# A change to a kernel

A Trainium2 kernel in Tile. Each change is traced through the code before it is run; then its result is given, and at the end why.

## The inputs

From the reference program:

~~~python
D_MODEL = 1024
BATCH = 1
SEQ = 256
DEPTH = 1
CHUNK = 64
SSM_INNER = 1024
SSM_HEAD_DIM = 64
SSM_HEADS = SSM_INNER // SSM_HEAD_DIM
SSM_GROUPS = 2
SSM_STATE = 128
SSM_CONV = 4
SSM_CONV_DIM = SSM_INNER + 2 * SSM_GROUPS * SSM_STATE
LRU_WIDTH = 1024
LRU_BLOCKS = 16
LRU_BLOCK = LRU_WIDTH // LRU_BLOCKS
LRU_CONV = 4
LRU_C = 8.0
FFN_DIM = 3072
FFN_CONV = 3
N_BRANCHES = 2
RMS_EPS = 1e-6
IN_SPLITS = (
    SSM_INNER,
    SSM_INNER + SSM_CONV_DIM,
    SSM_INNER + SSM_CONV_DIM + SSM_HEADS,
    SSM_INNER + SSM_CONV_DIM + SSM_HEADS + LRU_WIDTH,
    SSM_INNER + SSM_CONV_DIM + SSM_HEADS + 2 * LRU_WIDTH,
)
N_IN = SSM_INNER + SSM_CONV_DIM + SSM_HEADS + 2 * LRU_WIDTH + N_BRANCHES * D_MODEL
N_BRANCH = 4
BRANCH_W = D_MODEL // 2
DN_HEADS = 4
DN_DK = BRANCH_W // DN_HEADS
DN_DV = BRANCH_W // DN_HEADS
DN_CHUNK = 64
CONV_W = 4
GM_GROUPS = 4
GM_CH = BRANCH_W // GM_GROUPS
GM_CHUNK = 128
SW_HEADS = 8
SW_KV_HEADS = 2
SW_HD = BRANCH_W // SW_HEADS
def setup_inputs(seed=0):
    out = dict(first_inputs(seed))
    for name, value in second_inputs(seed + 1).items():
        if name != "x":
            out[name + "_2"] = value
    return out
def setup_inputs(seed=0):
    import zlib
    import numpy as np
    out = dict(_drawn_inputs(seed))
    spreads = {}
    factors = {'lru_br': 27.634,
     'lru_bi': 8.0,
     'gate_b': 7.344,
     'ffn_conv_b': 2.719,
     'norm_mem_2': 8.0,
     'gm_norm_2': 15.675,
     'sinks_2': 42.408,
     'a_log_2': 4.158,
     'dt_bias_2': 3.186,
     'dn_norm_2': 8.0,
     'spatial_b_2': 8.0}
    for name, (base, spread) in spreads.items():
        noise = np.random.default_rng([zlib.crc32(name.encode()), seed]).standard_normal(out[name].shape)
        drawn = base * np.exp(spread * noise) if base else spread * noise
        out[name] = __import__('jax').numpy.asarray(drawn.astype(out[name].dtype))
    for name, factor in factors.items():
        out[name] = (out[name] * factor).astype(out[name].dtype)
    return out
~~~

## The kernel

This version passes the check below. Parts that the changes do not touch are left out, as marked.

~~~python
from contextlib import ExitStack
import concourse.bass as bass
import concourse.tile as tile
from concourse import mybir
from concourse._compat import with_exitstack
from concourse.masks import make_identity
F32 = mybir.dt.float32
F32R = mybir.dt.float32r
AF = mybir.ActivationFunctionType
ALU = mybir.AluOpType
AX = mybir.AxisListType
P = 128
S = 256
D = 1024
NT = D // P
HW = 1024
EPS = 1e-6
NEG = -float(2.0**100)
NTP = 5
COLS = (
    ("mix_pre_norm", 8),
    ("ssm_conv_w", 48),
# ... lines 23 to 34 left out
    ("norm_pre_2", 8),
    ("norm_mem_2", 8),
    ("conv_w_2", 48),
    ("dn_norm_2", 1),
    ("gm_norm_2", 4),
)
COL = {}
NCOL = 0
# ... lines 43 to 45 left out
ROWS = (
# ... lines 47 to 53 left out
ROW = {}
NROW = 0
# ... lines 56 to 58 left out
class Weights:
    def __init__(self, tc, pool, chunks, raw_bufs, bufs):
        self.tc, self.nc, self.pool = tc, tc.nc, pool
        self.halves = [c[h] for c in chunks for h in range(2)]
        self.raw_bufs, self.bufs = raw_bufs, bufs
        self.nd = self.ns = self.i = 0
        self.raw, self.hl = {}, {}
        self.behind = None
        self.first = False
    def load(self, n):
        n = min(n, len(self.halves))
        while self.nd < n:
            j = self.nd
            raw = self.pool.tile([P, HW], F32, tag="wraw", name=f"wraw{j}", bufs=self.raw_bufs)
            self.nc.sync.dma_start(raw, self.halves[j])
            self.raw[j] = raw
            self.nd += 1
    def split(self, n):
        if self.first:
            with self.tc.high_priority():
                return self._split(n)
        if self.behind is None:
            return self._split(n)
        a, b = self.behind
        self.behind = None
        with self.tc.issue_after(a.ins), self.tc.issue_after(b.ins):
            self._split(n)
    def _split(self, n):
        nc = self.nc
        n = min(n, len(self.halves))
        while self.ns < n:
            j = self.ns
            self.load(j + self.raw_bufs)
            raw = self.raw.pop(j)
            hi = self.pool.tile([P, HW], F32R, tag="whi", name=f"whi{j}", bufs=self.bufs)
            lo = self.pool.tile([P, HW], F32R, tag="wlo", name=f"wlo{j}", bufs=self.bufs)
            nc.scalar.copy(hi, raw)
            nc.vector.tensor_tensor(out=lo, in0=raw, in1=hi.bitcast(F32), op=ALU.subtract)
            self.hl[j] = (hi, lo)
            self.ns += 1
    def next(self, kt=8):
        i = self.i
        self.i += 1
        self.split(2 * i + self.bufs)
        views = ([], [])
        for j in (2 * i, 2 * i + 1):
            for out, t in zip(views, self.hl.pop(j)):
                v = t.rearrange("p (k c) -> p k c", k=kt // 2)
                out += [v[:, k, :] for k in range(kt // 2)]
        return views
class Weave:
    def __init__(self, per_tick):
        self.tick, self.per_tick = 0, per_tick
        self.sides, self.events = {}, {}
    def event(self, name):
        self.events[name] = self.tick
    def add(self, name, gen):
        self.sides[name] = [gen, 0]
    def ready(self, w):
        if isinstance(w, tuple):
            return w[0] in self.events and self.tick >= self.events[w[0]] + w[1]
        return self.tick >= w
    def step(self, name):
        side = self.sides[name]
        try:
            w = next(side[0])
        except StopIteration:
            del self.sides[name]
            return
        side[1] = w if isinstance(w, tuple) else self.tick + w
    def join(self, name):
        while name in self.sides:
            w = self.sides[name][1]
            assert not isinstance(w, tuple) or w[0] in self.events, (name, w)
            self.step(name)
    def run(self, main):
        for w in main:
            if w is not None:
                self.join(w)
                continue
            self.tick += 1
            n = 0
            for name in list(self.sides):
                if n < self.per_tick and name in self.sides and self.ready(self.sides[name][1]):
                    self.step(name)
                    n += 1
@with_exitstack
def two_blocks_kernel(
    ctx: ExitStack,
    tc: tile.TileContext,
    x: bass.AP,
    mem: bass.AP,
    pcol: bass.AP,
    prow: bass.AP,
# ... lines 153 to 169 left out
):
    nc = tc.nc
    cp = ctx.enter_context(tc.tile_pool(name="cp", bufs=1))
    wp = ctx.enter_context(tc.tile_pool(name="wp", bufs=1))
    big = ctx.enter_context(tc.tile_pool(name="big", bufs=1))
    tp = ctx.enter_context(tc.tile_pool(name="tp", bufs=2))
    sm = ctx.enter_context(tc.tile_pool(name="sm", bufs=2))
    pp = ctx.enter_context(tc.tile_pool(name="pp", bufs=4, space=bass.MemoryType.PSUM))
    pm = ctx.enter_context(tc.tile_pool(name="pm", bufs=4, space=bass.MemoryType.PSUM))
    def bank(name):
        return pm.tile([P, 512], F32, tag="pm", name=name)
    def pbank(name):
        return pp.tile([P, 512], F32, tag="pp", name=name)
    def act8(tag, name, dt=F32, n=NT):
        return big.tile([P, n, S], dt, tag=tag, name=name)
    def tmp(name, n=512, tag="t", bufs=NTP):
        return tp.tile([P, n], F32, tag=tag, bufs=bufs, name=name)
    def v2(ap):
        return ap.rearrange("p (j t) -> p j t", j=2)
    def v4(ap):
        return ap.rearrange("p (h c) -> p h c", h=4)
# ... lines 191 to 204 left out
    W = Weights(tc, wp, chunks, 3, 5)
    X = big.tile([P, 2, D], F32, tag="X", name="X")
    nc.sync.dma_start(X[:, 0, :], x[0:P, :])
    nc.scalar.dma_start(X[:, 1, :], x[P : 2 * P, :])
    pc = cp.tile([P, NCOL], F32, name="pc")
    nc.sync.dma_start(pc, pcol)
    W.load(2)
    wsmall = cp.tile([P, 8, 24], F32, name="wsmall")
    nc.sync.dma_start(wsmall, wsm.rearrange("p (k c) -> p k c", k=8))
    W.load(3)
    pr = cp.tile([P, NROW], F32, name="pr")
    nc.sync.dma_start(pr, prow)
    def col(name, i):
        c = COL[name] + i
        return pc[:, c : c + 1]
    def row(name):
        r = ROW[name]
        return pr[:, r : r + dict(ROWS)[name]]
    ident = cp.tile([P, P], F32, name="ident")
    ident2r = cp.tile([P, 2 * P], F32R, name="ident2r")
    identr = ident2r[:, 0:P]
    one = cp.tile([P, P], F32, name="one1")
    triu = cp.tile([P, P], F32, name="triu")
    low2r = cp.tile([P, 2 * P], F32R, name="low2r")
    sel16 = cp.tile([32, 16], F32R, name="sel16")
    sel4 = cp.tile([8, 4], F32R, name="sel4")
    swmr = cp.tile([P, 3 * P], F32R, name="swmr")
    eps1 = cp.tile([P, 1], F32, name="eps1")
    epsq = cp.tile([P, 1], F32, name="epsq")
    warm = cp.tile([P, 1], F32, name="warm")
    def constants():
        nc.vector.memset(eps1, EPS)
        nc.vector.memset(epsq, EPS * 128.0)
        nc.scalar.sqrt(warm, eps1)
        make_identity(nc, ident)
        nc.gpsimd.memset(one, 1.0)
        nc.gpsimd.affine_select(
            out=triu, in_=one, compare_op=ALU.is_ge, fill=0.0, base=0,
            pattern=[[1, P]], channel_multiplier=-1,
        )
        tril = tmp("tril", P)
        nc.gpsimd.affine_select(
            out=tril, in_=one, compare_op=ALU.is_ge, fill=0.0, base=0,
            pattern=[[-1, P]], channel_multiplier=1,
        )
        for i in range(2):
            nc.vector.tensor_copy(ident2r[:, i * P : (i + 1) * P], ident)
        for sel, n in ((sel16, 16), (sel4, 4)):
            nc.vector.tensor_tensor(out=sel, in0=ident[0 : 2 * n, 0:n],
                                    in1=ident[0 : 2 * n, n : 2 * n], op=ALU.add)
        for i in range(2):
            nc.vector.tensor_scalar(low2r[:, i * P : (i + 1) * P], triu, -NEG, NEG,
                                    op0=ALU.mult, op1=ALU.add)
        for i in (0, 2):
            nc.vector.tensor_scalar(swmr[:, i * P : (i + 1) * P], tril, -NEG, NEG,
                                    op0=ALU.mult, op1=ALU.add)
        nc.vector.tensor_scalar(swmr[:, P : 2 * P], tril, NEG, None, op0=ALU.mult)
    def split(hi, lo, src):
        nc.scalar.copy(hi, src)
        nc.vector.tensor_tensor(out=lo, in0=src, in1=hi.bitcast(F32), op=ALU.subtract)
    def small_w(c0, n, nm):
        a = cp.tile([P, 8, 2 * n], F32R, name=f"{nm}a")
        split(a[:, :, 0:n], a[:, :, n : 2 * n], wsmall[:, :, c0 : c0 + n])
        return a
    def small_proj(o, hh, hl, a, n, nm):
        pf = bank(f"{nm}f")
        for k in range(8):
# ... lines 272 to 277 left out
        f = sm.tile([32, S], F32, tag="spf", name=f"{nm}_f", bufs=1)
# ... lines 279 to 281 left out
        for tt in range(2):
# ... lines 283 to 285 left out
        nc.vector.tensor_reduce(
            o, ps[:, 0 : 4 * n].rearrange("p (t a c) -> p t c a", t=2, a=2), axis=AX.X,
            op=ALU.add)
    def rows(o, cat, src, nm, wait):
        n = cat.shape[3]
        split(cat[:, :, 0, :], cat[:, :, 1, :], src)
        yield wait
        pT = bank(nm)
        for tt in range(2):
            nc.tensor.transpose(pT[0 : 2 * n, tt * P : (tt + 1) * P],
                                cat[:, tt].rearrange("p a n -> p (a n)").bitcast(F32), ident)
        nc.vector.tensor_copy(o[:, 0:S], pT[0 : 2 * n, 0:S])
        if o.shape[1] > S:
            nc.vector.tensor_copy(o[:, S : S + P], pT[0 : 2 * n, P:S])
    def softplus(o, v, n, nm):
        ab = sm.tile([P, n], F32, tag="spa", name=f"{nm}_ab", bufs=1)
        nc.vector.tensor_scalar(ab, v, -1.0, None, op0=ALU.mult)
        nc.vector.tensor_tensor(out=ab, in0=ab, in1=v, op=ALU.max)
        e = sm.tile([P, n], F32, tag="spe", name=f"{nm}_e", bufs=1)
        nc.scalar.activation(e, ab, AF.Exp, scale=-1.0)
        den = sm.tile([P, n], F32, tag="spd", name=f"{nm}_den", bufs=1)
        nc.vector.tensor_scalar(den, e, 2.0, None, op0=ALU.add)
        nc.vector.reciprocal(den, den)
        nc.vector.tensor_tensor(out=e, in0=e, in1=den, op=ALU.mult)
        s2 = sm.tile([P, n], F32, tag="sps", name=f"{nm}_s2", bufs=1)
        nc.vector.tensor_tensor(out=s2, in0=e, in1=e, op=ALU.mult)
        q = sm.tile([P, n], F32, tag="spq", name=f"{nm}_q", bufs=1)
        nc.vector.tensor_scalar(q, s2, 2.0 / 15.0, None, op0=ALU.mult)
        for c in (13, 11, 9, 7, 5, 3):
            nc.vector.scalar_tensor_tensor(
                q, in0=q, scalar=2.0 / c, in1=s2, op0=ALU.add, op1=ALU.mult)
        nc.vector.scalar_tensor_tensor(q, in0=q, scalar=2.0, in1=e, op0=ALU.add, op1=ALU.mult)
        nc.vector.scalar_tensor_tensor(o, in0=v, scalar=0.0, in1=q, op0=ALU.max, op1=ALU.add)
    def mm3(o, wh, wl, xh, xl, first, last):
        nc.tensor.matmul(o, wh, xh, start=first, stop=False)
        nc.tensor.matmul(o, wh, xl, start=False, stop=False)
        nc.tensor.matmul(o, wl, xh, start=False, stop=last)
    def proj_fm(name, xh, xl, kouter=False):
        wh, wl = W.next()
        if kouter:
            ps = [pbank(f"{name}_{j}")[:, 0:S] for j in range(2)]
            for k in range(8):
                for j in range(2):
                    f = slice(j * P, (j + 1) * P)
                    mm3(ps[j], wh[k][:, f], wl[k][:, f], xh[:, k, :], xl[:, k, :],
                        k == 0, k == 7)
                if k % 2 == 1 and k < 7:
                    yield
            return ps, None
        b = pbank(name)
        ps = [b[:, 0:S], b[:, S : 2 * S]]
        for j in range(2):
            f = slice(j * P, (j + 1) * P)
            for k in range(8):
                mm3(ps[j], wh[k][:, f], wl[k][:, f], xh[:, k, :], xl[:, k, :], k == 0, k == 7)
                if k % 4 == 3 and j + k < 8:
                    yield
        return ps, v2(b)
    def proj_tm(name, xk, nchunk, done, halve=False):
        w2 = (512, S if halve else 512)
        ps = [[(c0, pbank(f"{name}_{tt}{c0}")) for c0 in range(0, 512, w2[tt])]
              for tt in range(2)]
        for c in range(nchunk):
            wh, wl = W.next(4)
            for tt in range(2):
                t = slice(tt * P, (tt + 1) * P)
                for c0, b in ps[tt]:
                    q = slice(c0, c0 + w2[tt])
                    for k in range(4):
                        h, l = xk(4 * c + k)
                        mm3(b[:, 0 : w2[tt]], h[:, t], l[:, t], wh[k][:, q], wl[k][:, q],
                            c == 0 and k == 0, c == nchunk - 1 and k == 3)
                        if k == 1 and w2[tt] == 512:
                            yield
                    if c == nchunk - 1:
                        with tc.high_priority():
                            done(tt, c0, b[:, 0 : w2[tt]])
                    yield
    def rstd(o, ss, scale):
        nc.vector.tensor_tensor(out=o, in0=ss[:, 0:1], in1=ss[:, 1:2], op=ALU.add)
        i = nc.scalar.activation(o, o, AF.Sqrt, bias=eps1, scale=scale)
        nc.vector.reciprocal(o, o)
        return i
    def norm_tm(h, src, nm):
        rs = []
        for i, s in enumerate(src):
            ss = sm.tile([P, 2], F32, tag="nss", name=f"{nm}{i}_ss", bufs=4)
            sq = tmp(f"{nm}{i}_sq0")
            nc.scalar.activation(sq, s[:, 0:512], AF.Square, accum_out=ss[:, 0:1])
            sq = tmp(f"{nm}{i}_sq1")
            nc.vector.scalar_tensor_tensor(
                sq, in0=s[:, 512:1024], scalar=1.0, in1=s[:, 512:1024], op0=ALU.mult,
                op1=ALU.mult, accum_out=ss[:, 1:2])
            rs.append((sm.tile([P, 1], F32, tag="nr", name=f"{nm}{i}_r", bufs=4), ss))
        for (r, ss), s, o in zip(rs, src, h):
            a = rstd(r, ss, 1.0 / D)
            for g in range(2):
                q = slice(g * 512, (g + 1) * 512)
                b = nc.vector.tensor_scalar(o[:, q], s[:, q], r, None, op0=ALU.mult)
        return a, b
    def to_fm(h, hh, hl, wname, nm, wait, each=None):
        banks = [bank(f"{nm}_t{b}") for b in range(4)]
        for tt in range(2):
            for b in range(4):
                for j in range(2):
                    k = 2 * b + j
                    nc.tensor.transpose(banks[b][:, j * S + tt * P : j * S + (tt + 1) * P],
                                        h[:, tt, k * P : (k + 1) * P], ident)
            if tt == 0:
                yield wait
        with tc.high_priority():
            for b in range(4):
                two = [(2 * b + j, banks[b][:, j * S : (j + 1) * S]) for j in range(2)]
                for k, ps in two:
                    nc.scalar.activation(hh[:, k, :], ps, AF.Identity, scale=col(wname, k))
                for k, ps in two:
                    nc.vector.scalar_tensor_tensor(
                        hl[:, k, :], in0=ps, scalar=col(wname, k),
                        in1=hh[:, k, :].bitcast(F32), op0=ALU.mult, op1=ALU.subtract)
                if each:
                    each(b)
    def out_proj(nm, xk, nchunk, i, then):
        wrow = big.tile([P, D], F32, tag="wrow", name=f"{nm}_wrow")
        nc.sync.dma_start(wrow, post[i])
        O = big.tile([P, 2, D], F32, tag="b0", name=f"{nm}_O")
        ss = sm.tile([P, 2, 3], F32, tag="oss", name=f"{nm}_oss", bufs=1)
        nc.scalar.sqrt(warm, eps1)
        for g in range(2):
            def done(tt, c0, ps):
                n = ps.shape[1]
                i = g + c0 // S
                q = slice(g * 512 + c0, g * 512 + c0 + n)
                sq = tmp(f"{nm}_osq{g}{tt}{c0}", n)
                nc.scalar.activation(sq, ps, AF.Square, accum_out=ss[:, tt, i : i + 1])
                nc.vector.tensor_tensor(out=O[:, tt, q], in0=ps, in1=wrow[:, q], op=ALU.mult)
                if i == 1 and n == S:
                    nc.vector.tensor_tensor(out=ss[:, tt, 1:2], in0=ss[:, tt, 0:1],
                                            in1=ss[:, tt, 1:2], op=ALU.add)
                if q.stop == D:
                    r = sm.tile([P, 1], F32, tag="nr", name=f"{nm}_or{tt}", bufs=4)
                    rstd(r, ss[:, tt, i - 1 : i + 1], 1.0 / D)
                    then(tt, O, r)
            yield from proj_tm(f"{nm}{g}", xk, nchunk, done, g == 1)
    def add_residual(tt, O, r):
        for g in range(2):
            q = slice(g * 512, (g + 1) * 512)
            nc.vector.scalar_tensor_tensor(
                X[:, tt, q], in0=O[:, tt, q], scalar=r, in1=X[:, tt, q],
                op0=ALU.mult, op1=ALU.add)
    def rowbc(o, hi, lo, i):
        nc.tensor.matmul(o, hi[:, i : i + 1].to_broadcast([P, P]), identr,
                         start=True, stop=False)
        nc.tensor.matmul(o, lo[:, i : i + 1].to_broadcast([P, P]), identr,
                         start=False, stop=True)
    def conv(outs, ps, wname, tiles, n, taps, bname=None):
        for o, p, i in zip(outs, ps, tiles):
            w = col(wname, (taps - 1) * n + i)
            if bname is None:
                nc.scalar.activation(o, p, AF.Identity, scale=w)
            else:
                nc.scalar.activation(o, p, AF.Identity, scale=w, bias=col(bname, i))
        for o, p, i in zip(outs, ps, tiles):
            for d in range(1, taps):
                nc.vector.scalar_tensor_tensor(
                    o[:, d:S], in0=p[:, 0 : S - d], scalar=col(wname, (taps - 1 - d) * n + i),
                    in1=o[:, d:S], op0=ALU.mult, op1=ALU.add)
    HH = act8("HH", "HH1", F32R)
    HL = act8("HL", "HL1", F32R)
    wv = Weave(1)
    lamc = COL["lru_lambda"]
    nlam = cp.tile([P, 8], F32, name="nlam")
    sp8 = cp.tile([P, 8], F32, name="sp8")
    nsp8 = cp.tile([P, 8], F32, name="nsp8")
    lw = big.tile([P, 2, 8, P], F32, tag="lw", name="lw")
    dtab, baab = [], []
    ea = sm.tile([P, 16], F32, name="ea", bufs=1)
    ea2 = sm.tile([P, 4], F32, name="ea2", bufs=1)
    dt = sm.tile([P, 2, 16], F32, name="dt", bufs=1)
    cs = sm.tile([P, 48], F32, name="cs", bufs=1)
    csc = sm.tile([P, 2, 2, 16], F32R, name="csc", bufs=1)
    csT = sm.tile([32, 384], F32R, name="csT", bufs=1)
    ncs = sm.tile([P, 32], F32, name="ncs", bufs=1)
    ncb = sm.tile([P, 16], F32, name="ncb", bufs=1)
    def side_dt():
# ... lines 470 to 476 left out
        adt = sm.tile([P, 2, 16], F32, name="adt", bufs=1)
# ... lines 478 to 493 left out
    bBC = big.tile([P, 2048], F32, tag="b9", name="bBC")
    BC = bBC[:, 0:1024].rearrange("p (k t) -> p k t", k=4)
    CB = bBC[:, 1024 : 1024 + 768].rearrange("p (g l) -> p g l", g=2)
    XS = act8("b0", "XS")
    XD = big.tile([P, 2, D], F32, tag="b1", name="XD")
    def side_ssd():
# ... lines 500 to 514 left out
        def decay(h):
            pe = bank(f"pe{h}")
            nc.tensor.matmul(pe[:, 0:384], sel16[:, h : h + 1].to_broadcast([32, P]), csT,
                             start=True, stop=False)
            nc.tensor.matmul(pe[:, 0:256], identr, low2r, start=False, stop=True)
            M = tmp(f"M{h}", 384, tag="pt", bufs=4)
            nc.scalar.activation(M[:, 0:128], pe[:, 0:128], AF.Exp, bias=ncs[:, h : h + 1])
            nc.scalar.activation(
                M[:, 128:256], pe[:, 128:256], AF.Exp, bias=ncs[:, 16 + h : 17 + h])
            nc.scalar.activation(M[:, 256:384], pe[:, 256:384], AF.Exp, bias=ncb[:, h : h + 1])
            nc.vector.tensor_tensor(out=M, in0=M, in1=CB[:, h // 8, :], op=ALU.mult)
            Ms[h] = M
        def head(h):
# ... lines 528 to 530 left out
            M = Ms.pop(h)
# ... lines 532 to 567 left out
    XC = act8("b3", "XC")
    RB = act8("b6", "RB")
    IB = act8("b7", "IB")
    GY = act8("b8", "GY")
    YBH = act8("b4", "YBH", F32R)
    LA = act8("b5", "LA")
    yb = {}
    def side_lru():
        yield ("ssd", 0)
        W.first = True
# ... lines 578 to 610 left out
        yield ("ly", 0)
        with tc.issue_after(root.ins):
            for hf in range(2):
                q = slice(4 * hf, 4 * hf + 4)
                nc.scalar.activation(GY[:, q, :], GY[:, q, :], AF.Gelu_apprx_tanh)
        YBL = act8("b5", "YBL", F32R)
        for hf in range(2):
            q = slice(4 * hf, 4 * hf + 4)
            nc.vector.tensor_tensor(out=GY[:, q, :], in0=GY[:, q, :], in1=RB[:, q, :],
                                    op=ALU.mult)
            split(YBH[:, q, :], YBL[:, q, :], GY[:, q, :])
        yb["l"] = YBL
    ya = {}
    def side_gn():
        yield ("ssd", 0)
        yield ("z", 0)
        SZ = ya["sz"]
        sq = tmp("gnsq")
        for g in range(2):
            z = SZ[:, 4 * g : 4 * g + 4, :]
            nc.scalar.activation(z, z, AF.Silu)
        for g in range(2):
            for i in range(4 * g, 4 * g + 4, 2):
                q = slice(i, i + 2)
                nc.vector.tensor_tensor(out=XS[:, q, :], in0=XS[:, q, :], in1=SZ[:, q, :],
                                        op=ALU.mult)
            nc.scalar.square(SZ[:, 4 * g : 4 * g + 4, :], XS[:, 4 * g : 4 * g + 4, :])
            a = SZ[:, 4 * g : 4 * g + 2, :]
            nc.vector.tensor_tensor(out=a, in0=a, in1=SZ[:, 4 * g + 2 : 4 * g + 4, :],
                                    op=ALU.add)
            nc.vector.tensor_tensor(out=sq[:, g * S : (g + 1) * S], in0=SZ[:, 4 * g, :],
                                    in1=SZ[:, 4 * g + 1, :], op=ALU.add)
        yield 8
        pg = bank("pgn")
        for i in range(4):
            nc.tensor.matmul(pg[:, i : i + 1], sq[:, i * P : (i + 1) * P], one[:, 0:1],
                             start=True, stop=True)
        r = sm.tile([P, 4], F32, name="gnr", bufs=1)
        nc.scalar.activation(r, pg[:, 0:4], AF.Sqrt, bias=eps1, scale=1.0 / 512)
        nc.vector.reciprocal(r, r)
        rh = sm.tile([P, 4], F32R, name="gnrh", bufs=1)
        rl = sm.tile([P, 4], F32R, name="gnrl", bufs=1)
        split(rh, rl, r)
        yield ("lru", 26)
        r = bank("pgr")
        for i in range(4):
            rowbc(r[:, i * P : (i + 1) * P], rh, rl, i)
        YAH = act8("b6", "YAH", F32R)
        YAL = act8("b7", "YAL", F32R)
        for i in range(8):
# ... lines 661 to 664 left out
            if i % 2 == 1:
                q = slice(i - 1, i + 1)
                split(YAH[:, q, :], YAL[:, q, :], XS[:, q, :])
        ya["h"], ya["l"] = YAH, YAL
    em = {}
    def side_mem():
        yield ("pa", 0)
        MEM = big.tile([P, 2, D], F32, tag="b1", name="MEM")
        for tt in range(2):
            nc.sync.dma_start(MEM[:, tt, :], mem[tt * P : (tt + 1) * P, :])
        yield 2
        EH = act8("b6", "EH", F32R)
        EL = act8("b7", "EL", F32R)
        m = [MEM[:, tt, :] for tt in range(2)]
        norm_tm(m, m, "mem")
        yield 10
        yield from to_fm(MEM, EH, EL, "norm_mem_2", "mem", 1)
        em["h"], em["l"] = EH, EL
    def side_next(nm, O, hh, hl, wname):
        yield (f"{nm}0", 6)
        yield from to_fm(O[0], hh, hl, wname, nm, (f"{nm}1", 6))
    def residual(nm, hold):
        def then(tt, O, r):
            add_residual(tt, O, r)
            W.behind = norm_tm([O[:, tt, :]], [X[:, tt, :]], f"{nm}{tt}")
            hold[:] = [O]
            wv.event(f"{nm}{tt}")
        return then
    def block1(HH, HL):
        for p in (4, 5, 0, 1, 2, 3):
            ps, _ = yield from proj_fm(f"xbc{p}", HH, HL, p == 4)
            two = (2 * p, 2 * p + 1)
            conv([BC[:, i - 8, :] if p >= 4 else XS[:, i, :] for i in two], ps, "ssm_conv_w",
                 two, 12, 4, "ssm_conv_b")
            dst = BC[:, 2 * p - 8 : 2 * p - 6, :] if p >= 4 else XS[:, 2 * p : 2 * p + 2, :]
            nc.scalar.activation(dst, dst, AF.Silu)
            wv.event("bc" if p == 5 else f"xs{p}")
            yield
        SZ = ya["sz"] = act8("b2", "SZ")
        for p in range(4):
            _, b = yield from proj_fm(f"z{p}", HH, HL)
            nc.scalar.copy(SZ[:, 2 * p : 2 * p + 2, :], b)
            yield
        wv.event("z")
        for p in range(4):
            ps, _ = yield from proj_fm(f"lx{p}", HH, HL)
            two = (2 * p, 2 * p + 1)
            conv([XC[:, i, :] for i in two], ps, "lru_conv_w", two, 8, 4, "lru_conv_b")
            wv.event(f"lx{p}")
            yield
        for p in range(4):
            _, b = yield from proj_fm(f"ly{p}", HH, HL)
            nc.scalar.copy(GY[:, 2 * p : 2 * p + 2, :], b)
            yield
        wv.event("ly")
        G = [act8("b1", "G0"), act8("b9", "G1")]
        for p in range(8):
            ps, _ = yield from proj_fm(f"g{p}", HH, HL)
            for j in range(2):
                i = 2 * p + j
                nc.scalar.activation(G[i // 8][:, i % 8, :], ps[j], AF.Sigmoid,
                                     bias=col("gate_b", i))
            yield
        yield "lru"
        yield "gn"
        W.first = False
        MG = act8("b3", "MG")
        for p in range(4):
            _, b = yield from proj_fm(f"pa{p}", ya["h"], ya["l"])
            q = slice(2 * p, 2 * p + 2)
            nc.vector.tensor_tensor(out=MG[:, q, :], in0=b, in1=G[0][:, q, :], op=ALU.mult)
            yield
        wv.event("pa")
        MH = act8("b8", "MH", F32R)
        ML = act8("b2", "ML", F32R)
        for p in range(4):
            _, b = yield from proj_fm(f"pb{p}", YBH, yb["l"])
            q = slice(2 * p, 2 * p + 2)
            t = v2(tmp(f"mg{p}"))
            nc.vector.tensor_tensor(out=t, in0=b, in1=G[1][:, q, :], op=ALU.mult)
            nc.vector.tensor_tensor(out=t, in0=t, in1=MG[:, q, :], op=ALU.add)
            split(MH[:, q, :], ML[:, q, :], t)
            yield
        O = []
        HH = act8("HH", "HH2", F32R)
        HL = act8("HL", "HL2", F32R)
        wv.add("n2", side_next("n2", O, HH, HL, "ffn_pre_norm"))
        yield from out_proj("o", lambda k: (MH[:, k, :], ML[:, k, :]), 2, 0,
                            residual("n2", O))
        yield "mem"
        bKV.append(big.tile([P, 2, 1024], F32, tag="lw", name="bKV"))
        MK = bKV[0][:, 0].rearrange("p (k t) -> p k t", k=4)
        for p in range(2):
            _, b = yield from proj_fm(f"mk{p}", em["h"], em["l"])
            nc.scalar.copy(MK[:, 2 * p : 2 * p + 2, :], b)
            yield
        yield "n2"
        FH = [act8(f"b{3 + i}", f"FH{i}", F32R) for i in range(3)]
        FL = [act8(f"b{(9, 1, 8)[i]}", f"FL{i}", F32R) for i in range(3)]
        for p in range(12):
            cv = []
            for a in range(2):
                ps, _ = yield from proj_fm(f"fu{a}_{p}", HH, HL, p + a == 0)
                c = v2(tmp(f"fc{a}_{p}"))
                i = 24 * a + 2 * p
                conv([c[:, 0, :], c[:, 1, :]], ps, "ffn_conv_w", (i, i + 1), 48, 3,
                     "ffn_conv_b")
                cv.append(c)
                if a == 0:
                    yield
            nc.scalar.activation(cv[0], cv[0], AF.Gelu_apprx_tanh)
            nc.vector.tensor_tensor(out=cv[0], in0=cv[0], in1=cv[1], op=ALU.mult)
            q = slice(2 * (p % 4), 2 * (p % 4) + 2)
            split(FH[p // 4][:, q, :], FL[p // 4][:, q, :], cv[0])
            yield
        O = []
        HH = act8("HH", "HH3", F32R)
        HL = act8("HL", "HL3", F32R)
        wv.add("n3", side_next("n3", O, HH, HL, "norm_pre_2"))
        yield from out_proj("fd", lambda k: (FH[k // 8][:, k % 8, :], FL[k // 8][:, k % 8, :]),
                            6, 1, residual("n3", O))
        MV = bKV[0][:, 1].rearrange("p (t c) -> p t c", t=2)
        yield from proj_tm("mv", lambda k: (em["h"][:, k, :], em["l"][:, k, :]), 2,
                           lambda tt, _, ps: nc.scalar.copy(MV[:, tt, :], ps))
        yield "n3"
        yield from block2(HH, HL, MK, MV)
    def bc4(ap):
        return ap.unsqueeze(2).to_broadcast([P, 4, P])
    def per4(ap):
        return ap.unsqueeze(1).to_broadcast([P, 4, P])
    def block2(HH, HL, MK, MV):
        lws = big.tile([P, 16, P], F32, tag="b8", name="lws")
# ... lines 797 to 800 left out
        bGS = big.tile([P, 2, 4, S], F32, tag="b0", name="bGS")
        bXV = big.tile([P, 2, 4, S], F32, tag="b2", name="bXV")
        KQ = big.tile([P, 4, 2, S], F32, tag="b3", name="KQ")
        bXY = big.tile([P, 4, 4, P], F32, tag="b4", name="bXY")
        bLA = big.tile([P, 4, 4, P], F32, tag="b5", name="bLA")
        bVO = big.tile([P, 2, 4, S], F32, tag="b6", name="bVO")
        bM = big.tile([P, 2048], F32, tag="b7", name="bM")
        bZ = big.tile([P, 2, 4, S], F32, tag="b9", name="bZ")
        bZ3 = big.tile([P, 4, S], F32, tag="wrow", name="bZ3")
# ... lines 810 to 813 left out
        GU = bGS[:, 0]
        SQ = bGS[:, 1]
        XQ = bXV[:, 0]
        GV = bXV[:, 1].rearrange("p (t a) c -> p t (a c)", t=2)
        VF = bVO[:, 0]
        VT = [v4(bVO[:, 1].rearrange("p h t -> p (h t)")[:, tt * 512 : (tt + 1) * 512])
              for tt in range(2)]
        OT = bVO[:, 0].rearrange("p (c h) (i t) -> p c (h i) t", c=2, i=2)
        QE = v4(bM[:, 0:512])
        KD = v4(bM[:, 512:1024])
        SKV = v2(bM[:, 1024:1536])
        SV = v2(bM[:, 1536:1792])
        Z = [bXV[:, 1], bZ[:, 0], bZ[:, 1], bZ3]
        EE = [bLA[:, 2], bLA[:, 3]]
        LT = [bLA[:, 0], bLA[:, 1]]
        XI = [bXY[:, 0], bXY[:, 1]]
        YI = [bXY[:, 2], bXY[:, 3]]
        ba = sm.tile([P, 2, 8], F32, name="ba", bufs=1)
        beta = sm.tile([P, 2, 4], F32, name="beta", bufs=1)
        gg = sm.tile([P, 2, 4], F32, name="gg", bufs=1)
        gc = sm.tile([P, 12], F32, name="gc", bufs=1)
        kds = sm.tile([P, 4], F32, name="kds", bufs=1)
        e1 = sm.tile([P, 4], F32, name="e1", bufs=1)
        neg1 = sm.tile([P, 4], F32, name="neg1", bufs=1)
        rn = sm.tile([P, 2, 2, 4], F32, name="rn", bufs=1)
        wk = sm.tile([P, 2, 4], F32, name="wk", bufs=1)
        def side_decay():
# ... lines 841 to 856 left out
            gcc = sm.tile([P, 2, 2, 4], F32R, name="gcc", bufs=1)
            gcT = sm.tile([8, S], F32R, name="gcT", bufs=1)
            ngc = sm.tile([P, 8], F32, name="ngc", bufs=1)
# ... lines 860 to 879 left out
        def side_delta():
# ... lines 881 to 940 left out
            def even(ap, l):
                return ap.rearrange("p (b a i) -> p b a i", a=2, i=1 << l)[:, :, 0, :]
            def even4(ap, l):
                return ap.rearrange("p h (b a i) -> p h b a i", a=2, i=1 << l)[:, :, :, 0, :]
            Ts = [None, None]
            for l in range(1, 7):
# ... lines 947 to 964 left out
                for c in range(2):
                    px = bank(f"pix{l}{c}")
                    for h in range(4):
                        T = Ts[c][:, h * 64 : (h + 1) * 64]
# ... lines 969 to 983 left out
            def solve(c):
                ps = bank(f"pvn{c}")
                for h in range(4):
                    nc.tensor.matmul(ps[:, h * P : (h + 1) * P], YI[c][:, h, :], VT[c][:, h, :],
                                     start=True, stop=True)
                nc.vector.tensor_tensor(out=VT[c], in0=v4(ps), in1=bc4(wk[:, c, :]),
                                        op=ALU.mult)
            oss = sm.tile([P, 2, 4], F32, name="oss2", bufs=1)
            def squares(c):
                sq = v4(tmp(f"osq{c}"))
                nc.scalar.square(sq, OT[:, c, :, :])
                nc.vector.tensor_reduce(oss[:, c, :], sq, axis=AX.X, op=ALU.add)
# ... lines 996 to 1041 left out
        def side_spatial():
            yield ("gv", 0)
            for tt in range(2):
                gss = sm.tile([P, 2], F32, tag="gss", name=f"gss{tt}")
# ... lines 1046 to 1049 left out
                r = sm.tile([P, 1], F32, tag="gr", name=f"gr{tt}")
# ... lines 1051 to 1070 left out
        def side_window():
# ... lines 1072 to 1080 left out
            def scores(hd):
# ... lines 1082 to 1089 left out
                mx = sm.tile([P, 2], F32, tag="smx", name=f"smx{hd}")
# ... lines 1091 to 1095 left out
                PB = tmp(f"PB{hd}", 384, tag="pt", bufs=4)
                su = sm.tile([P, 4], F32, tag="ssu", name=f"ssu{hd}")
# ... lines 1098 to 1110 left out
            def turn(hd):
                PB = PBs.pop(hd)
                pt = bank(f"pst{hd}")
                for b in range(3):
                    nc.tensor.transpose(pt[:, b * P : (b + 1) * P], PB[:, b * P : (b + 1) * P],
                                        ident)
                PT = tmp(f"PT{hd}", 384, tag="pt", bufs=4)
                nc.scalar.copy(PT, pt[:, 0:384])
                PTs[hd] = PT
            def values(hd):
# ... lines 1121 to 1125 left out
                PT = PTs.pop(hd)
# ... lines 1127 to 1143 left out
        def side_memory():
# ... lines 1145 to 1147 left out
            def scores(h):
# ... lines 1149 to 1153 left out
                mx = sm.tile([P, 2], F32, tag="xmx", name=f"xmx{h}")
                nc.vector.tensor_reduce(mx, v2(ps), axis=AX.X, op=ALU.max)
                nc.vector.tensor_scalar(mx, mx, -xsc, None, op0=ALU.mult)
                PB = v2(tmp(f"XPB{h}", tag="pt", bufs=4))
                su = sm.tile([P, 2], F32, tag="xsu", name=f"xsu{h}")
# ... lines 1159 to 1167 left out
            def turn(h):
                PB = PBs.pop(h)
                pt = bank(f"pxt2{h}")
                for tt in range(2):
                    for m in range(2):
                        nc.tensor.transpose(pt[:, m * S + tt * P : m * S + (tt + 1) * P],
                                            PB[:, tt, m * P : (m + 1) * P], ident)
                PT = v2(tmp(f"XPT{h}", tag="pt", bufs=4))
                nc.scalar.copy(PT, v2(pt))
                PTs[h] = PT
            def values(h):
                PT = PTs.pop(h)
                po = bank(f"pxo{h}")
                for m in range(2):
                    nc.tensor.matmul(po[:, 0:S], MV[:, m, h * P : (h + 1) * P], PT[:, m, :],
                                     start=m == 0, stop=m == 1)
                nc.vector.tensor_copy(XQ[:, h, :], po[:, 0:S])
# ... lines 1185 to 1196 left out
        def side_branch(n, ev):
            yield (ev, 0)
            yield (f"z{n}", 0)
            y = big.tile([P, 2, 4, S], F32R, tag="b4" if n in (3, 1) else "b5", name=f"yhl{n}")
            nc.scalar.activation(Z[n], Z[n], AF.Silu)
            nc.vector.tensor_tensor(out=yb2[n], in0=yb2[n], in1=Z[n], op=ALU.mult)
            split(y[:, 0], y[:, 1], yb2[n])
            yhl[n] = y
        def branch0():
            nc.scalar.activation(Z[0], Z[0], AF.Silu)
            yield 2
            y = big.tile([P, 2, 4, S], F32R, tag="b5", name="yhl0")
# ... lines 1209 to 1250 left out
        _, b = yield from proj_fm("skv", HH, HL)
        nc.scalar.copy(SKV, b)
        wv.event("skv")
        yield
        yield from proj_tm(
            "gv", lambda k: (HH[:, k, :], HL[:, k, :]), 2,
            lambda tt, _, ps: nc.scalar.activation(GV[:, tt, :], ps, AF.Gelu_apprx_tanh))
        wv.event("gv")
        for p in range(2):
# ... lines 1260 to 1264 left out
        for n in (3, 2, 1, 0):
            if n == 0:
                yield "spatial"
            for p in range(2):
                _, b = yield from proj_fm(f"z2{n}{p}", HH, HL)
                nc.scalar.copy(Z[n][:, 2 * p : 2 * p + 2, :], b)
                if p == 1:
                    wv.event(f"z{n}")
# ... lines 1273 to 1277 left out
        MG = act8("b3", "MG2")
        order = (3, 2, 1, 0)
        for n in order:
# ... lines 1281 to 1299 left out
            if n == order[-1]:
                MH = act8("HH", "MH2", F32R)
                ML = act8("HL", "ML2", F32R)
            for c in range(2):
                wh, wl = W.next(4)
                for p in range(2):
                    b = pbank(f"up{n}{c}{p}")
                    for j in range(2):
                        f = slice((2 * p + j) * P, (2 * p + j + 1) * P)
                        for k in range(4):
                            mm3(b[:, j * S : (j + 1) * S], wh[k][:, f], wl[k][:, f],
                                yhl[n][:, 0, k, :], yhl[n][:, 1, k, :], k == 0, k == 3)
                        if j == 0:
                            yield
                    q = slice(4 * c + 2 * p, 4 * c + 2 * p + 2)
                    g = G2[:, q, :]
                    if n == order[0]:
                        nc.vector.tensor_tensor(out=MG[:, q, :], in0=v2(b), in1=g, op=ALU.mult)
                    else:
                        t = v2(tmp(f"mg2{n}{c}{p}"))
                        nc.vector.tensor_tensor(out=t, in0=v2(b), in1=g, op=ALU.mult)
                        nc.vector.tensor_tensor(out=MG[:, q, :], in0=MG[:, q, :], in1=t,
                                                op=ALU.add)
                        if n == order[-1]:
                            split(MH[:, q, :], ML[:, q, :], MG[:, q, :])
                    yield
        def store(tt, O, r):
            for g in range(2):
                q = slice(g * 512, (g + 1) * 512)
                nc.vector.scalar_tensor_tensor(
                    X[:, tt, q], in0=O[:, tt, q], scalar=r, in1=X[:, tt, q],
                    op0=ALU.mult, op1=ALU.add)
                nc.sync.dma_start(out[tt * P : (tt + 1) * P, q], X[:, tt, q])
        yield from out_proj("o2", lambda k: (MH[:, k, :], ML[:, k, :]), 2, 2, store)
    bKV = []
    def program():
        h0 = big.tile([P, 2, D], F32, tag="b2", name="h0")
        with tc.manual_schedule(engines={nc.scalar.engine, nc.vector.engine}):
            constants()
            two = range(2)
            norm_tm([h0[:, tt, :] for tt in two], [X[:, tt, :] for tt in two], "n1")
            W.split(1)
            for _ in to_fm(h0, HH, HL, "mix_pre_norm", "n1", 0,
                           lambda b: W.split((1, 2, 3, 3)[b])):
                pass
            dtab.append(small_w(0, 16, "wdt"))
            baab.append(small_w(16, 8, "wba"))
            nc.scalar.activation(ea, row("ssm_a_log"), AF.Exp)
            nc.scalar.activation(ea2, row("a_log_2"), AF.Exp)
            nc.vector.tensor_scalar(nlam, pc[:, lamc : lamc + 8], -1.0, None, op0=ALU.mult)
        nc.sync.dma_start(lw, lruw.rearrange("p (a k c) -> p a k c", a=2, k=8))
        yield from block1(HH, HL)
    with tc.manual_schedule(engines={nc.tensor.engine}):
        wv.add("dt", side_dt())
        wv.add("ssd", side_ssd())
        wv.add("lru", side_lru())
        wv.add("gn", side_gn())
        wv.add("mem", side_mem())
        wv.run(program())
    assert not wv.sides
_ARGS = (
    "x", "mem", "pcol", "prow", "wsm", "lruw", "wsT", "lvl", "post", "w_in", "w_pa", "w_pb",
    "w_o", "w_mk", "w_mv", "w_fu", "w_fd", "w_in2", "w_up2", "w_o2",
)
def _layout(inp):
    import numpy as np
    def a(name):
        return np.asarray(inp[name])
    def tiles(w, width=256):
        k, n = w.shape
        kt = HW // width
        v = w.reshape(k // (2 * kt * P), 2, kt, P, n // width, width)
        return np.ascontiguousarray(v.transpose(4, 0, 1, 3, 2, 5)).reshape(-1, 2, P, HW)
    def cols(v):
        return v.reshape(-1, P).T
    d = {"x": a("x")[0], "mem": a("mem_2")[0]}
    d["post"] = np.stack([
        np.broadcast_to(a(n)[0][None, :], (P, D))
        for n in ("mix_post_norm", "ffn_post_norm", "norm_post_2")])
    parts = []
    for name, n in COLS:
# ... lines 1381 to 1384 left out
        assert c.shape == (P, n), (name, c.shape)
        parts.append(c)
    d["pcol"] = np.ascontiguousarray(np.concatenate(parts, axis=1))
    rows = np.concatenate([a(name)[0].reshape(-1) for name, _ in ROWS])
    d["prow"] = np.ascontiguousarray(np.broadcast_to(rows[None, :], (P, NROW)))
    w = a("w_in")[0]
    wz, wx, wdt, wy, wlx, wg = np.split(w, [1024, 2560, 2576, 3600, 4624], axis=1)
    xbc = tiles(wx)[[4, 5, 0, 1, 2, 3]]
    d["w_in"] = np.concatenate([xbc, tiles(wz), tiles(wlx), tiles(wy), tiles(wg)])
# ... lines 1394 to 1405 left out
    for name, n in (("q", 512), ("k", 512), ("v", 512), ("dz", 512), ("ba", 8), ("gu", 512),
                    ("gv", 512), ("gz", 512), ("sq", 512), ("skv", 256), ("sz", 512),
                    ("xq", 512), ("xz", 512), ("g", 4096)):
        w2[name] = w[:, o : o + n]
        o += n
    heads = [0, 4, 1, 5, 2, 6, 3, 7]
    def perm(m, axis):
        shape = m.shape[:axis] + (8, 64) + m.shape[axis + 1 :]
        return np.take(m.reshape(shape), heads, axis=axis).reshape(m.shape)
# ... lines 1415 to 1428 left out
    lw = np.zeros((P, 2, 8, P), np.float32)
# ... lines 1430 to 1446 left out
def kernel(**inputs):
# ... lines 1448 to 1453 left out
    for name in _ARGS:
        v = lay[name]
        arrays[f"in_{name}_dram"] = v
        args.append(nc.dram_tensor(
            f"in_{name}_dram", v.shape, mybir.dt.from_np(v.dtype), kind="ExternalInput").ap())
    args.append(nc.dram_tensor("out_0_dram", (S, D), F32, kind="ExternalOutput").ap())
# ... lines 1460 to 1464 left out
~~~

## The check

Each version is built for the chip and then run in the instruction-level simulator with its race detector on. The run must end, and the outputs must be finite and agree with the reference within bounds. A version can fail by a data race, a semaphore race, a deadlock, NaN or inf, wrong values, a read of memory that it has not written, or a refusal by the build. The simulator fills memory that was never written with NaN and refuses most reads of bytes that still belong to an earlier tile. Tile gives a tile its slot at its first write; tiles of one tag take their slots in the order in which the code first writes them, while other ready work may be reordered; a deadlock over slots is found when the kernel is built.

## Change 1, to the kernel above

~~~diff
--- before.py
+++ after.py
@@ -79,9 +79,9 @@
                 return self._split(n)
         if self.behind is None:
             return self._split(n)
-        a, b = self.behind
+        i = self.behind
         self.behind = None
-        with self.tc.issue_after(a.ins), self.tc.issue_after(b.ins):
+        with self.tc.issue_after(i.ins):
             self._split(n)
     def _split(self, n):
         nc = self.nc
@@ -260,8 +260,9 @@
                                     op0=ALU.mult, op1=ALU.add)
         nc.vector.tensor_scalar(swmr[:, P : 2 * P], tril, NEG, None, op0=ALU.mult)
     def split(hi, lo, src):
-        nc.scalar.copy(hi, src)
+        i = nc.scalar.copy(hi, src)
         nc.vector.tensor_tensor(out=lo, in0=src, in1=hi.bitcast(F32), op=ALU.subtract)
+        return i
     def small_w(c0, n, nm):
         a = cp.tile([P, 8, 2 * n], F32R, name=f"{nm}a")
         split(a[:, :, 0:n], a[:, :, n : 2 * n], wsmall[:, :, c0 : c0 + n])
@@ -367,22 +368,15 @@
         nc.vector.reciprocal(o, o)
         return i
     def norm_tm(h, src, nm):
-        rs = []
-        for i, s in enumerate(src):
-            ss = sm.tile([P, 2], F32, tag="nss", name=f"{nm}{i}_ss", bufs=4)
-            sq = tmp(f"{nm}{i}_sq0")
-            nc.scalar.activation(sq, s[:, 0:512], AF.Square, accum_out=ss[:, 0:1])
-            sq = tmp(f"{nm}{i}_sq1")
-            nc.vector.scalar_tensor_tensor(
-                sq, in0=s[:, 512:1024], scalar=1.0, in1=s[:, 512:1024], op0=ALU.mult,
-                op1=ALU.mult, accum_out=ss[:, 1:2])
-            rs.append((sm.tile([P, 1], F32, tag="nr", name=f"{nm}{i}_r", bufs=4), ss))
-        for (r, ss), s, o in zip(rs, src, h):
-            a = rstd(r, ss, 1.0 / D)
-            for g in range(2):
-                q = slice(g * 512, (g + 1) * 512)
-                b = nc.vector.tensor_scalar(o[:, q], s[:, q], r, None, op0=ALU.mult)
-        return a, b
+        ss = sm.tile([P, 2], F32, tag="nss", name=f"{nm}_ss", bufs=4)
+        r = sm.tile([P, 1], F32, tag="nr", name=f"{nm}_r", bufs=4)
+        nc.scalar.activation(h, src, AF.Square, accum_out=ss[:, 0:1])
+        nc.scalar.activation(r, ss[:, 0:1], AF.Sqrt, bias=eps1, scale=1.0 / D)
+        nc.vector.reciprocal(r, r)
+        for g in range(2):
+            q = slice(g * 512, (g + 1) * 512)
+            i = nc.vector.tensor_scalar(h[:, q], src[:, q], r, None, op0=ALU.mult)
+        return i
     def to_fm(h, hh, hl, wname, nm, wait, each=None):
         banks = [bank(f"{nm}_t{b}") for b in range(4)]
         for tt in range(2):
@@ -404,12 +398,13 @@
                         in1=hh[:, k, :].bitcast(F32), op0=ALU.mult, op1=ALU.subtract)
                 if each:
                     each(b)
-    def out_proj(nm, xk, nchunk, i, then):
+    def out_proj(nm, xk, nchunk, i, then, last):
         wrow = big.tile([P, D], F32, tag="wrow", name=f"{nm}_wrow")
         nc.sync.dma_start(wrow, post[i])
         O = big.tile([P, 2, D], F32, tag="b0", name=f"{nm}_O")
         ss = sm.tile([P, 2, 3], F32, tag="oss", name=f"{nm}_oss", bufs=1)
-        nc.scalar.sqrt(warm, eps1)
+        with tc.issue_after(last.ins):
+            nc.scalar.sqrt(warm, eps1)
         for g in range(2):
             def done(tt, c0, ps):
                 n = ps.shape[1]
@@ -675,10 +670,11 @@
         yield 2
         EH = act8("b6", "EH", F32R)
         EL = act8("b7", "EL", F32R)
-        m = [MEM[:, tt, :] for tt in range(2)]
-        norm_tm(m, m, "mem")
+        HM = big.tile([P, 2, D], F32, tag="lw", name="HM")
+        for tt in range(2):
+            norm_tm(HM[:, tt, :], MEM[:, tt, :], f"mem{tt}")
         yield 10
-        yield from to_fm(MEM, EH, EL, "norm_mem_2", "mem", 1)
+        yield from to_fm(HM, EH, EL, "norm_mem_2", "mem", 1)
         em["h"], em["l"] = EH, EL
     def side_next(nm, O, hh, hl, wname):
         yield (f"{nm}0", 6)
@@ -686,7 +682,7 @@
     def residual(nm, hold):
         def then(tt, O, r):
             add_residual(tt, O, r)
-            W.behind = norm_tm([O[:, tt, :]], [X[:, tt, :]], f"{nm}{tt}")
+            W.behind = norm_tm(O[:, tt, :], X[:, tt, :], f"{nm}{tt}")
             hold[:] = [O]
             wv.event(f"{nm}{tt}")
         return then
@@ -743,14 +739,14 @@
             t = v2(tmp(f"mg{p}"))
             nc.vector.tensor_tensor(out=t, in0=b, in1=G[1][:, q, :], op=ALU.mult)
             nc.vector.tensor_tensor(out=t, in0=t, in1=MG[:, q, :], op=ALU.add)
-            split(MH[:, q, :], ML[:, q, :], t)
+            last = split(MH[:, q, :], ML[:, q, :], t)
             yield
         O = []
         HH = act8("HH", "HH2", F32R)
         HL = act8("HL", "HL2", F32R)
         wv.add("n2", side_next("n2", O, HH, HL, "ffn_pre_norm"))
         yield from out_proj("o", lambda k: (MH[:, k, :], ML[:, k, :]), 2, 0,
-                            residual("n2", O))
+                            residual("n2", O), last)
         yield "mem"
         bKV.append(big.tile([P, 2, 1024], F32, tag="lw", name="bKV"))
         MK = bKV[0][:, 0].rearrange("p (k t) -> p k t", k=4)
@@ -775,14 +771,14 @@
             nc.scalar.activation(cv[0], cv[0], AF.Gelu_apprx_tanh)
             nc.vector.tensor_tensor(out=cv[0], in0=cv[0], in1=cv[1], op=ALU.mult)
             q = slice(2 * (p % 4), 2 * (p % 4) + 2)
-            split(FH[p // 4][:, q, :], FL[p // 4][:, q, :], cv[0])
+            last = split(FH[p // 4][:, q, :], FL[p // 4][:, q, :], cv[0])
             yield
         O = []
         HH = act8("HH", "HH3", F32R)
         HL = act8("HL", "HL3", F32R)
         wv.add("n3", side_next("n3", O, HH, HL, "norm_pre_2"))
         yield from out_proj("fd", lambda k: (FH[k // 8][:, k % 8, :], FL[k // 8][:, k % 8, :]),
-                            6, 1, residual("n3", O))
+                            6, 1, residual("n3", O), last)
         MV = bKV[0][:, 1].rearrange("p (t c) -> p t c", t=2)
         yield from proj_tm("mv", lambda k: (em["h"][:, k, :], em["l"][:, k, :]), 2,
                            lambda tt, _, ps: nc.scalar.copy(MV[:, tt, :], ps))
@@ -1321,7 +1317,7 @@
                         nc.vector.tensor_tensor(out=MG[:, q, :], in0=MG[:, q, :], in1=t,
                                                 op=ALU.add)
                         if n == order[-1]:
-                            split(MH[:, q, :], ML[:, q, :], MG[:, q, :])
+                            last = split(MH[:, q, :], ML[:, q, :], MG[:, q, :])
                     yield
         def store(tt, O, r):
             for g in range(2):
@@ -1330,14 +1326,14 @@
                     X[:, tt, q], in0=O[:, tt, q], scalar=r, in1=X[:, tt, q],
                     op0=ALU.mult, op1=ALU.add)
                 nc.sync.dma_start(out[tt * P : (tt + 1) * P, q], X[:, tt, q])
-        yield from out_proj("o2", lambda k: (MH[:, k, :], ML[:, k, :]), 2, 2, store)
+        yield from out_proj("o2", lambda k: (MH[:, k, :], ML[:, k, :]), 2, 2, store, last)
     bKV = []
     def program():
         h0 = big.tile([P, 2, D], F32, tag="b2", name="h0")
         with tc.manual_schedule(engines={nc.scalar.engine, nc.vector.engine}):
             constants()
-            two = range(2)
-            norm_tm([h0[:, tt, :] for tt in two], [X[:, tt, :] for tt in two], "n1")
+            for tt in range(2):
+                norm_tm(h0[:, tt, :], X[:, tt, :], f"n1{tt}")
             W.split(1)
             for _ in to_fm(h0, HH, HL, "mix_pre_norm", "n1", 0,
                            lambda b: W.split((1, 2, 3, 3)[b])):
~~~

### Trace

1. Hunks in diff order.
- `Weights.split`: `self.behind` becomes one instruction instead of a pair, so there is one `issue_after` context.
- Nested `split(hi, lo, src)`: returns the ScalarE copy.
- `norm_tm`: takes one source and one destination. The Square covers 1024 columns into `h`, with sum in `ss[:, 0:1]`; the Sqrt is on ScalarE, then reciprocal and two scalings. It uses tags `nss` and `nr`, and no longer `t`.
- `out_proj`: new argument `last`; `nc.scalar.sqrt(warm, eps1)` sits under `issue_after(last.ins)`.
- `side_mem`: new tile `HM`, [P, 2, 1024] F32, tag `lw`; `to_fm` reads `HM` instead of `MEM`.
- `residual`, `block1`, `block2`, `program`: call sites follow, and `last` is bound in three loops.

2. `behind`. `residual.then` stores `norm_tm(...)`, whose return is `i`, the second `nc.vector.tensor_scalar`. `Weights.split` does `i = self.behind` and uses `i.ins`; the earlier code used `b.ins` on the same kind of object, so the attribute exists. The lost edge came from the ScalarE Sqrt to the `whi` copies. Did that edge carry data? The copy reads `raw` and writes `hi`; the Sqrt touches a [P,1] statistic. shows nothing is shared, so only the issue order changes. The `lo` subtracts still queue behind `i`, which was traced earlier, so the edge points forward. First trip: tt=0 sets `behind`; tt=1 of the same chunk overwrites it before the next `W.next`; then `mk0` (or `mv`) consumes it and sets None.

3. `split` return. `i = nc.scalar.copy(hi, src)` is used later as `last.ins`. Does a copy give back an object with `.ins`? The printed code takes `.ins` from `nc.scalar.activation` (via `rstd`) and `nc.vector.tensor_scalar`. The copy is a ScalarE builder of the same family, and nothing printed contradicts it; a small residual doubt stays on it.

4. `last` bindings. In `block1` the first is set at p=0..3 of the `pb` loop, and `out_proj("o", ...)` receives p=3's copy. The second is rebound at p=0..11; `fd` receives p=11's. In `block2` the binding sits under `if n == order[-1]`, n=0, with c and p in {0,1}; four bindings occur, the last at c=1, p=1, before `out_proj("o2", ..., store, last)`. All three calls pass six positional arguments. Inside `out_proj`, `last` is a parameter, and `mm3`'s own `last` is a separate local.

5. Can the new edge close a cycle? It runs from an earlier ScalarE copy to the `warm` Sqrt. The copy needs `t`, MG products and PSUM results from earlier TensorE work. None of those waits on `warm`, which no printed consumer reads after the Sqrt. The TensorE order is manual, yet every matmul feeding `last` precedes `out_proj`'s matmuls. That question closes at the position of `last = split(...)`, ahead of `out_proj`.

6. `norm_tm` data. Square over [P,1024] F32 writes `h`, then `accum_out` writes `ss[:, 0:1]`. The following Sqrt reads that column on the same engine. The Trainium skill warns that a ScalarE accumulator output read by the next instruction without a semaphore can be stale. In this kernel the dependency goes through the tile `ss`, whose writes and reads Tile tracks, generating the semaphores itself. `ss[:, 1:2]` is never written; is it read? `scale=1.0 / D` applies to `ss[:, 0:1]` only, so no NaN enters. Arithmetic: sqrt(sum/1024 + 1e-6), then reciprocal; formerly two halves were added first, so the value differs by rounding only.

7. `h` as scratch. The Square leaves x² in `h`; both `tensor_scalar` trips, q=0:512 and 512:1024, overwrite all 1024 columns from `src`. This requires `h` and `src` to be distinct. Calls: `h0` (tag b2) against `X`; `O` (b0) against `X`; `HM` (lw) against `MEM` (b1). All are distinct, and the one in-place call was replaced. For `O`, `add_residual` reads `O` on VectorE before ScalarE writes it; that is a write-after-read on one tile, tracked, and further forced because the Square reads the `X` which both `add_residual` instructions write.

8. Tag `lw`, one slot. Sizes: `lw` 2·8·128·4 = 8192 bytes, `HM` 2·1024·4 = 8192, `bKV` 8192, so the slot does not grow. First-write order: `lw` by the DMA in `program`, `HM` by the Square in `side_mem`, `bKV` by the `mk0` copy. Are `lw`'s readers all issued before `HM`'s first write? `block1` does `yield "lru"`, which joins that side, before the `pa` loop; `side_mem` starts with `yield ("pa", 0)`. The readers in `side_lru` are left out, but the side is exhausted at the join. Are `HM`'s readers issued before `bKV`? `yield "mem"` joins `side_mem`, including both transpose groups of `to_fm`, before `bKV.append(...)` and the `mk` matmuls. In TensorE's manual order the `HM` transposes therefore precede `mk0`, and releasing `HM` needs nothing later.

9. `HM` filled before use: tt=0 and tt=1 write `HM[:, tt, :]`, all columns, before `to_fm` reads `h[:, tt, k*P:(k+1)*P]`, k=0..7. `MEM` is now only read, and frees b1 after the scalings; FL1 takes b1 later. b6 and b7 are unchanged.

10. Small tags. `nr` has 4 slots: per residual tt, one from `done` and one from `norm_tm`, each released by its scalings; the mem pair adds two. All consumers are VectorE or ScalarE work written shortly after, so no holder waits on a later slot. `t` has fewer users than before.

11. Start-up under the manual order of ScalarE and VectorE. ScalarE: warm Sqrt, Square 0, Sqrt 0, Square 1, Sqrt 1. VectorE: constants, reciprocal 0, scale 0 twice, reciprocal 1, scale 1 twice. `eps1` is set first by VectorE memset. Each wait points to an instruction earlier on the other queue, so the two lists interleave without a cycle. `W.split(1)` follows with `behind` None.

12. `block2`, `side_lru` and others are partly left out; a hidden caller of `norm_tm` with list arguments cannot be excluded from the page, and no printed line suggests one.

13. Weighing. No fault was reached. The riskiest new access is ScalarE's first write of `HM` into the slot of `lw`; it is closed by `yield "lru"` before `pa` on one side and `yield "mem"` before `bKV` on the other. Lesser risks are the `.ins` of a copy and the accumulator read on one engine. The forecast is a pass.

Verdict before the run: it passes the check (chance of passing: 90 in 100).

### Result

The version passed the check.

## Why change 1 passed

A near version deadlocked:

~~~text
DeadlockException: Deadlock detected!
Tile fd_wrow_5013 (needed by I-5014, InstDMACopy from kernel.py::403) is waiting for a slot of tag 'wrow' of pool 'big' (bufs=1); all of that tag's slots are held by o_wrow_2943.
Tile HM_2675 (needed by I-2678, InstActivation from kernel.py::373) is waiting for a slot of tag 'b9' of pool 'big' (bufs=1); all of that tag's slots are held by G1_1804.
Tile whi71_2952 (needed by I-2954, InstTensorCopy from kernel.py::95) is waiting for a slot of tag 'whi' of pool 'wp' (bufs=5); all of that tag's slots are held by whi66_2715, whi67_2775, whi68_2781, whi69_2841, whi70_2847.
[cut]
~~~

From that version to this one:

~~~diff
--- before.py
+++ after.py
@@ -671,5 +671,5 @@
         EH = act8("b6", "EH", F32R)
         EL = act8("b7", "EL", F32R)
-        HM = big.tile([P, 2, D], F32, tag="b9", name="HM")
+        HM = big.tile([P, 2, D], F32, tag="lw", name="HM")
         for tt in range(2):
             norm_tm(HM[:, tt, :], MEM[:, tt, :], f"mem{tt}")
~~~

The riskiest point is the slot under `HM`. `side_mem` wakes on `("pa", 0)`, writes `HM` two ticks after it wakes, and after `yield 10` puts the `HM` transposes into TensorE's manual order. Each `pb` chunk gives 4 ticks (3 in `proj_fm`, 1 in the loop), so the transposes land at tick 13 after the event, ahead of the remaining `pb3` matmuls.

With `tag="b9"` the slot belongs to `G1`, whose last reader is the `pb3` product `in1=G[1][:, q, :]`. `HM` waits for that product, the product for the `pb3` matmuls, and these stand behind transposes that wait for `HM`. The message agrees: `HM_2675` waits on `G1_1804`, and `whi66` and `whi67` are still held. With 6+4+4+4+8 chunks, then four `pa`, `pb3` is chunk 33, halves 66 and 67. The `wrow` and `whi71` lines are likely consequences.

With `tag="lw"` the earlier holder `lw` is read on the `lru` side, which `yield "lru"` exhausts before the `pa` loop. `yield "mem"` then places all `HM` readers ahead of `bKV`. The rule, from the code and the message: a reused slot's last reader must not depend on matmuls ordered behind the new tile's transposes.

The trace in hindsight. Step 8 decided it: `yield "lru"` exhausts the earlier readers of `lw` before `("pa", 0)` can fire, and `yield "mem"` comes before `bKV`. The near run confirms that this slot choice was the real risk, although the trace did not count the ticks that put the transposes ahead of the rest of `pb3`. The pass settles the doubt of step 3, since the copy's `.ins` built, and that of step 12, since no hidden list-style call of `norm_tm` broke the build. Steps 8 and 12 rested partly on left-out lines of `side_lru` and others. The accumulator read in step 6 passed in the simulator; on a chip it is not run.

To carry over. When a new tile in a manually ordered TensorE program reuses a one-slot tag, count the ticks to its first transpose or matmul. Check that the old tile's last reader depends on no matmul ordered after that point.
